# A change to a kernel

A Trainium2 kernel in Tile. Each change is traced through the code before it is run; then its result is given, and at the end why.

## The inputs

From the reference program:

~~~python
D_MODEL = 2048
BATCH = 1
SEQ = 512
DEPTH = 1
DEC_BATCH = 8
DEC_SEQ = 4
PAST_LEN = 2048
PAGE_SIZE = 128
POOL_WIDTH = D_MODEL // 2
POOL_WINDOWS = (2, 4, 8, 16)
POOL_GROUPS = len(POOL_WINDOWS)
POOL_GROUP_DIM = POOL_WIDTH // POOL_GROUPS
POOL_STATE = max(POOL_WINDOWS) - 1
N_HEADS = 16
HEAD_DIM = 64
N_KV_HEADS = 4
GQA = N_HEADS // N_KV_HEADS
ATT_WIDTH = N_HEADS * HEAD_DIM
KV_WIDTH = N_KV_HEADS * HEAD_DIM
N_KV_ROWS = 4
N_KV_PROJ = 6
BLOCK = 64
TOP_N = 16
WINDOW = 512
Q_BLOCK = 64
N_ATT_GATES = 3
SSM_WIDTH = D_MODEL // 2
SSM_GROUP_DIM = 16
SSM_GROUPS = SSM_WIDTH // SSM_GROUP_DIM
SSM_STATE = 64
DT_MIN = 0.001
DT_MAX = 0.1
N_BRANCH = 3
EPS = 1e-6
NEG = -1e30
FORCE = 1e4
IN_SPLITS = (POOL_WIDTH, POOL_WIDTH, ATT_WIDTH, N_KV_PROJ * KV_WIDTH, N_HEADS * N_ATT_GATES,
             ATT_WIDTH, SSM_WIDTH, SSM_WIDTH, N_BRANCH * D_MODEL)
D_IN = sum(IN_SPLITS)
IN_OFFSETS = tuple(int(v) for v in np.cumsum(IN_SPLITS)[:-1])
~~~

The reference program's inputs, by name, type and shape:

~~~text
x_prompt: float32 [1, 512, 2048]
x_sample: float32 [8, 4, 2048]
cache_kv: float32 [1, 160, 128, 4, 4, 64]
page_table: int32 [8, 16]
state_win_kv: float32 [1, 8, 512, 2, 4, 64]
state_pool: float32 [1, 8, 15, 1024]
state_ssm: float32 [1, 8, 2, 64, 64]
g_pre: float32 [1, 2048]
g_post: float32 [1, 2048]
w_in: float32 [1, 2048, 13872]
w_pool: float32 [1, 4, 256, 256]
pool_scale: float32 [1, 1024]
pe_cmp: float32 [1, 2, 64, 64]
w_phi: float32 [1, 2, 64, 64, 64]
lam_re: float32 [1, 64, 64]
lam_im: float32 [1, 64, 64]
log_step: float32 [1, 64]
b_re: float32 [1, 64, 64, 16]
b_im: float32 [1, 64, 64, 16]
c_re: float32 [1, 64, 16, 64]
c_im: float32 [1, 64, 16, 64]
d_skip: float32 [1, 1024]
w_glu: float32 [1, 1024, 1024]
w_br_pool: float32 [1, 1024, 2048]
w_br_nsa: float32 [1, 1024, 2048]
w_br_ssm: float32 [1, 1024, 2048]
w_out: float32 [1, 2048, 2048]
~~~

## The kernel

This version passes the check below. Parts that the changes do not touch are left out, as marked.

~~~python
from contextlib import ExitStack
import numpy as np
import concourse.bass as bass
import concourse.tile as tile
from concourse import bacc, mybir
from concourse._compat import with_exitstack
from concourse.bass_utils import run_bass_kernel_spmd
F32 = mybir.dt.float32
F32R = mybir.dt.float32r
I32 = mybir.dt.int32
AF = mybir.ActivationFunctionType
OP = mybir.AluOpType
# ... lines 13 to 16 left out
TP = 512
NB = 8
TS = 4
TOK = TP + NB * TS
HALF = TOK // 2
NEG = -1e30
EPS = 1e-6
NPAGE = 16
NPOOL = 160
def tiles(kind, *r):
    return [(kind, i) for i in range(*r)]
M_LIST = (tiles("su", 8) + tiles("pu", 8) + tiles("ag", 1) + tiles("kv", 12) + tiles("q", 8)
          + tiles("az", 8) + tiles("pz", 8) + tiles("sz", 8) + tiles("mg", 48))
def unit_list():
    units = []
    for n, (kind, i) in enumerate(M_LIST):
        units += [("in", n, 0), ("in", n, 1)]
        if kind == "pu" and i % 2:
            units.append(("pool", i // 2))
# ... lines 36 to 40 left out
UNITS = unit_list()
@with_exitstack
def kernel_body(ctx, tc, a):
    nc = tc.nc
    pe, dve, act, pool, sp = nc.tensor, nc.vector, nc.scalar, nc.gpsimd, nc.sync
    ctx.enter_context(tc.manual_schedule())
    def P(name, bufs=1, **kw):
        return tc.tile_pool(name=name, bufs=bufs, **kw)
    def R(name, bufs=1):
        return tc.tile_pool(name=name, bufs=bufs, side="right")
    dram = ctx.enter_context(P("dram", space=DR))
    consts = ctx.enter_context(P("consts"))
    wraw_p = ctx.enter_context(P("wraw", 3))
    wsp_p = ctx.enter_context(P("wsp", 4))
    ev_p = ctx.enter_context(P("ev", 2))
    psd = ctx.enter_context(P("psd", 3, space=PS))
    psb = ctx.enter_context(P("psb", 2, space=PS))
    def bank(tag, bufs):
        return psb.tile([128, 512], F32, name=tag, tag=tag, bufs=bufs)
    def drt(name, shape):
        return dram.tile(shape, F32, name=name)
    gates = drt("gates", [48, 128, TOK])
    zsil = {k: drt(k + "_sil", [8, 128, TOK]) for k in ("az", "pz", "sz")}
    ypool = drt("ypool", [8, 128, TOK])
    yatt = drt("yatt", [8, 128, TOK])
    yssm = drt("yssm", [8, 128, TOK])
# ... lines 67 to 72 left out
    qd = drt("qd", [8, 128, TOK])
    kdr = drt("kdr", [2, 2, 128, TOK])
# ... lines 75 to 77 left out
    x_p = xs.enter_context(P("x"))
    ident = consts.tile([128, 128], F32, name="ident")
    rstd = consts.tile([128, TOK], F32, name="rstd")
    gpre = consts.tile([128, 16], F32, name="gpre")
    gpost = consts.tile([128, 16], F32, name="gpost")
    pscale = consts.tile([128, 8], F32, name="pscale")
# ... lines 84 to 106 stand in the diff
        pe.matmul(ps, lhsT=l, rhs=xh, start=False, stop=False)
        pe.matmul(ps, lhsT=h, rhs=xl, start=False, stop=stop)
    deferred = []
    def later(fn):
# ... lines 111 to 184 stand in the diff
    KCP = kc_p.tile([128, 2, 17], F32, name="kcp")
    VNEW = kc_p.tile([32, 2, 2, 128], F32, name="vnew")
    QB = kc_p.tile([128, 2, 8, 4, 2, 4], F32, name="qbd")
    KN = kc_p.tile([128, 2, 2, 32], F32, name="kn")
    GQ = kc_p.tile([128, 4, 48], F32, name="gq")
    done = set()
    sub = {}
    def cols(hf):
        return slice(hf * HALF, (hf + 1) * HALF)
    def scaled(out, hf, ps):
        dve.tensor_tensor(out[:, cols(hf)], ps[:, :HALF], rstd[:, cols(hf)], op=OP.mult)
    def ev_tile(name, dt=F32, bufs=None):
        return ev_p.tile([128, TOK], dt, name=name, **({"bufs": bufs} if bufs else {}))
    def ev_kv(i, hf, ps, st):
        kind, p = divmod(i, 2)
        if hf == 0:
            st["t"] = ev_tile("e0")
        t = st["t"]
        scaled(t, hf, ps)
# ... lines 204 to 206 left out
        if kind in (2, 4):
            later(lambda: sp.dma_start(kdr[(kind - 2) // 2, p], t))
            done.add(("kv", i))
            return
        def tr():
            b = bank("o", 1)
# ... lines 213 to 215 left out
        def fin(b):
            v = ev_tile("e1")[:, :512]
            if kind < 2:
                act.activation(v.rearrange("q (h t k e) -> q t k h e", h=2, t=4, k=2),
                               b.rearrange("q (t k h e) -> q t k h e", t=4, k=2, h=2), AF.Copy)
            else:
                act.activation(v, b, AF.Copy)
            def st1():
                if kind >= 2:
                    sp.dma_start(vdr[(kind - 3) // 2, p].rearrange("q t c -> q (t c)"), v)
                    return
                for dh in range(2):
                    sp.dma_start(kvn[kind, dh, :, :, p * 64:(p + 1) * 64].rearrange("t q c -> q t c"),
                                 v[:, dh * 256:(dh + 1) * 256].rearrange("q (t c) -> q t c", t=4))
            later(st1)
            if kind >= 2:
                b2 = bank("o", 1)
                pe.transpose(b2[:32, :128], t[:, 512:544], ident)
                later(lambda: act.activation(VNEW[:, (kind - 3) // 2, p, :], b2[:32, :128], AF.Copy))
            done.add(("kv", i))
        later(tr)
    def ev_q(i, hf, ps, st):
        if hf == 0:
            st["t"] = ev_tile("e0")
        t = st["t"]
        scaled(t, hf, ps)
# ... lines 242 to 244 left out
    def ev_ag(i, hf, ps, st):
        if hf == 0:
            st["t"] = ev_tile("e0")
        t = st["t"]
        scaled(t, hf, ps)
# ... lines 250 to 252 left out
        act.activation(s[:48], t[:48], AF.Tanh, scale=0.5)
        dve.tensor_scalar(s[:48], s[:48], 0.5, 0.5, op0=OP.mult, op1=OP.add)
        def tr():
# ... lines 256 to 258 left out
            b = bank("o", 1)
            for qt in range(4):
                pe.transpose(b[:, qt * 48:(qt + 1) * 48], s[:48, qt * 128:(qt + 1) * 128], ident[:48, :48])
            later(lambda: act.activation(GQ, b[:, :192].rearrange("q (t c) -> q t c", t=4), AF.Copy))
            done.add("ag")
        later(tr)
    def ev_silu(kind, i, hf, ps, st):
        if hf == 0:
            st["t"] = ev_tile("e0")
        t = st["t"]
        scaled(t, hf, ps)
# ... lines 270 to 272 left out
        act.activation(s, t, AF.Tanh, scale=0.5)
        def fin():
            dve.scalar_tensor_tensor(t, s, 1.0, t, op0=OP.add, op1=OP.mult)
            later(lambda: sp.dma_start(zsil[kind][i], t))
        later(fin)
    def ev_mg(i, hf, ps, st):
        if hf == 0:
            st["t"] = ev_tile("e0")
        t = st["t"]
        scaled(t, hf, ps)
# ... lines 283 to 285 left out
        act.activation(s, t, AF.Tanh, scale=0.5)
        later(lambda: sp.dma_start(gates[i], s))
    def ev_su(i, hf, ps, st):
        if hf == 0:
            st["t"] = ev_tile("e0")
        t = st["t"]
        v = t[:, :512].rearrange("q (j m) -> q m j", j=8)
        n0 = HALF // 8
        if hf == 0:
            dve.tensor_tensor(v[:, :n0], ps[:, :HALF].rearrange("q (m j) -> q m j", j=8),
                              rstd[:, :HALF].rearrange("q (m j) -> q m j", j=8), op=OP.mult)
            return
        n1 = 64 - n0
        dve.tensor_tensor(v[:, n0:], ps[:, :n1 * 8].rearrange("q (m j) -> q m j", j=8),
                          rstd[:, HALF:512].rearrange("q (m j) -> q m j", j=8), op=OP.mult)
        dve.tensor_tensor(t[:, 512:].rearrange("q (t b) -> q b t", t=4),
                          ps[:, n1 * 8:HALF].rearrange("q (b t) -> q b t", b=8),
                          rstd[:, 512:].rearrange("q (b t) -> q b t", b=8), op=OP.mult)
        def fin():
# ... lines 305 to 308 left out
            done.add(("su", i))
        later(fin)
    PD = {}
    def ev_pu(i, hf, ps, st):
        pp = sub["pp"]
        w = (2, 4, 8, 16)[i // 2]
        if hf == 0:
            e = st["e"] = pp.tile([128, 527], F32, name="pe_p")
            es = st["es"] = pp.tile([128, 8, 19], F32, name="pe_s")
            sp.dma_start(es[:, :, 0:15], a["poolT"][i])
            dve.memset(e[:, :15], 0.0)
            dve.tensor_tensor(e[:, 15:15 + HALF], ps[:, :HALF], rstd[:, :HALF], op=OP.mult)
            return
        e, es = st["e"], st["es"]
        dve.tensor_tensor(e[:, 15 + HALF:], ps[:, :512 - HALF], rstd[:, HALF:512], op=OP.mult)
        dve.tensor_tensor(es[:, :, 15:], ps[:, 512 - HALF:HALF].rearrange("q (b t) -> q b t", b=8),
                          rstd[:, 512:].rearrange("q (b t) -> q b t", b=8), op=OP.mult)
# ... lines 326 to 333 left out
        bufs = [(sA, cA), (sB, cB)]
        n = 0
        while k < w:
# ... lines 337 to 344 left out
        dve.scalar_tensor_tensor(o[:, 15:], cur[:, 15:], 1.0 / w, e[:, 15:], op0=OP.mult, op1=OP.subtract)
        dve.scalar_tensor_tensor(co[:, :, 15:], cs[:, :, 15:], 1.0 / w, es[:, :, 15:],
                                 op0=OP.mult, op1=OP.subtract)
        h = pp.tile([128, TOK], F32R, name="pdh", bufs=2)
        l = pp.tile([128, TOK], F32R, name="pdl", bufs=2)
        act.activation(h[:, :512], o[:, 15:], AF.Copy)
        act.activation(h[:, 512:].rearrange("q (b t) -> q b t", b=8), co[:, :, 15:], AF.Copy)
        dve.tensor_tensor(l[:, :512], o[:, 15:], h[:, :512].bitcast(F32), op=OP.subtract)
        dve.tensor_tensor(l[:, 512:].rearrange("q (b t) -> q b t", b=8), co[:, :, 15:],
                          h[:, 512:].bitcast(F32).rearrange("q (b t) -> q b t", b=8), op=OP.subtract)
        PD[i] = (h, l)
    EV = {"kv": ev_kv, "q": ev_q, "ag": ev_ag, "su": ev_su, "pu": ev_pu, "mg": ev_mg,
          "az": lambda *v: ev_silu("az", *v), "pz": lambda *v: ev_silu("pz", *v),
# ... lines 358 to 386 stand in the diff
                h, l = (whi.pop(v), wlo.pop(v)) if half else (whi[v], wlo[v])
                for k in range(8):
                    kk = (v - u + half) * 8 + k
                    mm3(ps[:, :HALF], h[:, k], l[:, k], XH[kk][:, c], XL[kk][:, c], kk == 0, kk == 15)
        step(u, mms, lambda: EV[kind](i, half, ps, st))
    def pool_unit(u, gi):
        for md in range(2):
            ps2 = [psum(), psum()]
            def mms():
                h, l = whi[u], wlo[u]
                for hf in range(2):
                    for k in range(2):
                        xh, xl = PD[2 * gi + k]
                        mm3(ps2[hf][:, :HALF], h[:, 2 * md + k], l[:, 2 * md + k], xh[:, cols(hf)],
                            xl[:, cols(hf)], k == 0, k == 1)
            if md == 0:
                step(u, mms, None)
            else:
                mms()
            t = ev_tile("e0")
            for hf in range(2):
                dve.tensor_scalar(t[:, cols(hf)], ps2[hf][:, :HALF], pscale[:, 2 * gi + md:2 * gi + md + 1], None,
                                  op0=OP.mult)
            later(lambda t=t, i=2 * gi + md: sp.dma_start(ypool[i], t))
        whi.pop(u), wlo.pop(u)
    IDX = consts.tile([128, 128], I32, name="idx")
    PT = consts.tile([1, 128], I32, name="ptrow")
# ... lines 414 to 419 left out
            pool.indirect_dma_start(out=dst, out_offset=None, in_=a[table],
                                    in_offset=bass.IndirectOffsetOnAxis(ap=IDX[:, col:col + 1], axis=0))
    def make_idx():
        pi = consts.tile([128, 1], I32, name="pidx")
        pool.iota(pi, pattern=[[0, 1]], base=0, channel_multiplier=1)
        pf = consts.tile([128, 1], F32, name="pidxf")
# ... lines 426 to 432 stand in the diff
    def g_compress():
        with ExitStack() as s:
            cp = s.enter_context(R("cmp"))
            wphi = cp.tile([128, 2, 32, 64], F32, name="wphi")
            sp.dma_start(wphi, a["wphi"])
            ca_s = ExitStack()
            cap = ca_s.enter_context(R("ca", 2))
            jobs = [(b, k) for b in range(8) for k in range(2)]
            tiles = {}
            def fetch(n, pages):
                if n >= len(jobs):
                    return
                b, k = jobs[n]
                if n not in tiles:
# ... lines 447 to 455 stand in the diff
                for d0, d1, pgs in ((0, 16, (0, 8)), (16, 32, (8, 16))):
                    fetch(n + 1, range(*pgs))
                    for d in range(d0, d1):
                        for kv2 in range(2):
                            pe.matmul(acc_b[kv2 * 64:(kv2 + 1) * 64, :64], lhsT=wphi[:, k, d, :],
                                      rhs=t[:, :, kv2, d], start=(d == 0), stop=(d == 31))
                    yield
                act.activation(KC[:, k, b, :], acc_b[:, :64], AF.Copy)
# ... lines 464 to 466 left out
    def g_compress_prompt():
        while not all(("kv", i) in done for i in range(4)):
            yield
        yield
        with ExitStack() as s:
            cp = s.enter_context(R("cmpp"))
# ... lines 473 to 484 left out
            for k in range(2):
                b_ = bank("s", 2)
# ... lines 487 to 493 left out
                act.activation(KCP[:, k, :], b_[:, :17], AF.Copy)
                dve.tensor_scalar(KCP[:, k, :16], KCP[:, k, :16], KCP[:, k, 16:17], None, op0=OP.add)
                dve.tensor_scalar(KC[:, k], KC[:, k], KCP[:, k, 16:17], None, op0=OP.add)
    def g_ssm():
        while ("su", 7) not in done:
            yield
        s = ExitStack()
        sq = s.enter_context(R("ssm"))
        SH = sq.tile([128, 2, 32, 73], F32, name="sh")
        AR = sq.tile([128, 2, 32, 9], F32, name="apow")
        BB = sq.tile([128, 2, 32, 16], F32, name="bb")
        CC = sq.tile([128, 2, 32, 16], F32, name="cc")
        S2 = sq.tile([128, 2, 32, 8], F32, name="s2")
        X = [sq.tile([128, 8, 80], F32, name=f"x{i}") for i in range(2)]
# ... lines 508 to 514 left out
        pq = pr_s.enter_context(R("ssmp"))
# ... lines 516 to 589 left out
        dve.reciprocal(den, den)
# ... lines 591 to 597 left out
        tt(t1, t1, t2, op=OP.subtract)
# ... lines 599 to 601 left out
        def cmul(o_r, o_i, xr_, xi_, yr_, yi_, t):
            tt(o_r, xr_, yr_, op=OP.mult)
            tt(t, xi_, yi_, op=OP.mult)
            tt(o_r, o_r, t, op=OP.subtract)
# ... lines 606 to 615 left out
        A8 = sq.tile([128, 2, 2, 32], F32, name="a8")
# ... lines 617 to 622 left out
        def load_x(i):
            x = X[i % 2]
            gs = slice(8 * i, 8 * i + 8)
# ... lines 626 to 634 left out
        wp = wk_s.enter_context(R("ssmw", 2))
        load_x(0)
        W = {}
        def make_w(i):
            if i >= 8:
                return
            g = slice(4 * i, 4 * i + 4)
            w = wp.tile([128, 2, 4, 8, 16], F32, name="w")
            pr_, pi_ = AR[:, 0, g, 7::-1], AR[:, 1, g, 7::-1]
            for e, r_, x1, x2, op in ((dve, 0, 0, 1, OP.subtract), (pool, 1, 1, 0, OP.add)):
# ... lines 645 to 652 left out
        for n in range(10):
            i = n - 2
            if i >= 0:
                for r_ in range(2):
                    v = B2.pop((i, r_))[:, :288].rearrange("q (g c) -> q g c", g=4)
                    act.activation(SH[:, r_, 4 * i:4 * i + 4, 9:73], v[:, :, 0:64], AF.Copy)
                    act.activation(S2[:, r_, 4 * i:4 * i + 4, :], v[:, :, 64:72], AF.Copy)
            i = n - 1
            if 0 <= i < 8:
                x = X[i % 2]
                m1 = wp.tile([128, 2, 4, 128], F32, name="m1")
                for r_ in range(2):
                    act.activation(m1[:, r_].rearrange("q g n -> q (g n)"), B1.pop((i, r_)), AF.Copy)
                for r_ in range(2):
                    b = bank("s", 2)
# ... lines 668 to 673 left out
            if n < 8:
                w = W.pop(n)
                for r_ in range(2):
                    b = bank("t", 2)
# ... lines 678 to 680 left out
                    B1[n, r_] = b
                make_w(n + 1)
                if n < 7:
                    load_x(n + 1)
            yield
        wk_s.close()
# ... lines 687 to 694 stand in the diff
                t2_ = rp.tile([128, 2, 32], F32, name="t2")
                m(t1_, A8[:, 0], prev, op=OP.mult)
                m(t2_, A8[:, 1], prev[:, ::-1], op=OP.mult)
# ... lines 698 to 703 stand in the diff
        for r_ in range(2):
            a4r = AR[:, 0, :, 4:5].to_broadcast([128, 32, 8])
            a4i = AR[:, 1, :, 4:5].to_broadcast([128, 32, 8])
            m(t1_[:, r_], a4r, h0v[:, r_], op=OP.mult)
            m(t2_[:, r_], a4i, h0v[:, 1 - r_], op=OP.mult)
            m(t1_[:, r_], t1_[:, r_], t2_[:, r_], op=OP.subtract if r_ == 0 else OP.add)
# ... lines 710 to 718 left out
        yp = yk_s.enter_context(R("ssmy", 1))
# ... lines 720 to 727 left out
        def make_u(i):
            if i >= 8:
                return
            g = slice(4 * i, 4 * i + 4)
# ... lines 732 to 734 left out
            for e, r_, x1, x2, op in ((dve, 0, cr_, nci, OP.add), (pool, 1, nci, cr_, OP.subtract)):
# ... lines 736 to 740 left out
            for k in range(2):
                q = slice(64 * k, 64 * k + 64)
# ... lines 743 to 746 left out
        for n in range(11):
            i = n - 3
            if 0 <= i < 8:
                ys = yp.tile([128, 8, 72], F32, name="ys")
                for h in range(2):
                    act.activation(ys[:, h::2], YB.pop((i, h))[:, :288].rearrange("q (g n) -> q g n", g=4),
                                   AF.Copy)
                def st(i=i, ys=ys):
                    gs = slice(8 * i, 8 * i + 8)
                    sp.dma_start(y_p[:, :, gs, :].rearrange("l c g m -> (l c) g m"), ys[:, :, 8:72])
                    sp.dma_start(y_s[:, :, gs, :].rearrange("l c g b -> (l c) g b"), ys[0:64, :, 0:8])
                later(st)
            i = n - 2
            if 0 <= i < 8:
                x, u = X[i % 2], U.pop(i)
                for pr2 in range(2):
                    b = YB[i, pr2] = bank("s", 2)
# ... lines 764 to 768 left out
                for g2 in range(4):
                    for r_ in range(2):
                        for pr2 in range(2):
                            q = slice(pr2 * 64, pr2 * 64 + 64)
# ... lines 773 to 777 left out
            if 0 <= i < 8:
                load_x(i)
                ks = yp.tile([128, 128], F32, name="ks", bufs=2)
                act.activation(ks, KB.pop(i)[:, :128], AF.Copy)
# ... lines 782 to 789 left out
            if i < 8:
                u = U[i]
                b = KB[i] = bank("t", 2)
# ... lines 793 to 803 left out
    def g_prompt():
        while not all(("q", i) in done for i in range(8)):
            yield
        s = ExitStack()
        ap_ = s.enter_context(R("pat", 3))
        VN = ap_.tile([128, 4, 2, 2, 128], F32, name="vn", bufs=1)
        qs_s = ExitStack()
        qp = qs_s.enter_context(R("qt"))
# ... lines 812 to 814 left out
        def load_q():
            t = qp.tile([128, 512], F32, name="qt", bufs=4)
            sp.dma_start(t, qd[len(QT), :, :512])
            QT.append(t)
# ... lines 819 to 835 left out
        for k in range(2):
            q = slice(64 * k, 64 * k + 64)
# ... lines 838 to 843 left out
        b = bank("t", 2)
# ... lines 845 to 847 left out
        sc = bank("s", 2)
# ... lines 849 to 857 left out
        for pg in range(8):
            p, g = divmod(pg, 4)
            for k in range(2):
                q = slice(64 * k, 64 * k + 64)
# ... lines 862 to 872 left out
        dve.tensor_tensor(pc, pc, mx[:, :, :, None].to_broadcast([128, 4, 16, 8]), op=OP.subtract)
        act.activation(pc, pc, AF.Exp, scale=0.125)
        dve.tensor_reduce(sm, pc, axis=AX.X, op=OP.add)
        dve.reciprocal(sm, sm)
# ... lines 877 to 880 left out
        b = bank("t", 2)
# ... lines 882 to 885 left out
        act.activation(pct, b, AF.Copy)
# ... lines 887 to 890 left out
        hs = [slice(0, 64), slice(64, 128)]
# ... lines 892 to 896 left out
        def make_ks(p, br, k):
# ... lines 898 to 900 left out
            act.activation(h, t, AF.Copy)
            dve.tensor_tensor(l, t, h.bitcast(F32), op=OP.subtract)
            KS[br, k] = (h, l)
        def make_qs(pg):
            QS[pg] = []
            for k in range(2):
                t = dup(qd[pg, hs[k], :512])
                q = ap_.tile([128, 512], F32R, name=f"qs{k}", bufs=2)
                act.activation(q, t, AF.Copy)
                o = hs[1]
                dve.tensor_tensor(q[o], t[o], q[o].bitcast(F32), op=OP.subtract)
                QS[pg].append(q)
        make_qs(0)
        for n in range(4):
            make_ks(0, *divmod(n, 2))
        yield
        items = [(pg, it, n == 0, n == 4) for pg in range(8) for n, it in enumerate(L)]
        ob = {}
        st = {}
        def do_s(n):
            pg, it, _, _ = items[n]
            st[n] = [bank("s", 2) for k in range(2)]
            for br, qt, off in it:
                nk = (qt + 1) * 128
                for k in range(2):
                    for j in range(2):
                        pe.matmul(st[n][k][:, off:off + nk], lhsT=QS[pg][k][:, qt * 128:(qt + 1) * 128],
                                  rhs=KS[br, k][j][:, :nk], start=(j == 0), stop=(j == 1))
        def do_soft(n):
            pg, it, _, _ = items[n]
# ... lines 931 to 934 left out
            for k in range(2):
# ... lines 936 to 942 left out
                for j, (br, qt, off) in enumerate(it):
                    nk = (qt + 1) * 128
                    act.activation(pt[:, off:off + nk], b[:, off:off + nk], AF.Exp, scale=0.125,
                                   bias=m_[:, k, j:j + 1], accum_out=s_[:, k, j:j + 1])
# ... lines 947 to 974 left out
        def do_pv(n):
            pg, it, first, last = items[n]
# ... lines 977 to 995 left out
        at = lambda i: seq[i] if 0 <= i < len(seq) else None
# ... lines 997 to 1018 left out
    def g_decode():
# ... lines 1020 to 1089 left out
        act.activation(pc, pc, AF.Exp, scale=0.125)
# ... lines 1091 to 1114 left out
        act.activation(pct.rearrange("q r n -> q (r n)"), b[:32], AF.Copy)
# ... lines 1116 to 1122 left out
        O = bank("o", 1)
# ... lines 1124 to 1131 left out
        eb = bank("s", 2)
# ... lines 1133 to 1137 left out
        ss_ = s.enter_context(R("ds", 2))
        jobs = [(r, br) for r in range(4) for br in range(2)]
        S, ready, freed = {}, set(), [0]
        def s_gen():
            for n, (r, br) in enumerate(jobs):
                nch = 4 if br == 0 else 1
                nk = nch * 512
                while freed[0] < n - 3:
# ... lines 1146 to 1148 left out
                for c in range(nch):
                    b = bank("s", 2)
                    for b2 in range(2):
                        t = kt.pop((r, c if br == 0 else 4, b2))
# ... lines 1153 to 1158 left out
                    if c == 0:
                        bn = bank("t", 2)
# ... lines 1161 to 1172 left out
                    else:
                        act.activation(t_s[:, :512], b, AF.Copy)
# ... lines 1175 to 1179 left out
                def soft1(t_s=t_s, mx_=mx_, sm_=sm_):
                    dve.tensor_reduce(mx_, t_s, axis=AX.X, op=OP.max)
                    dve.tensor_scalar(mx_, mx_, -0.125, None, op0=OP.mult)
                    act.activation(t_s, t_s, AF.Exp, scale=0.125, bias=mx_, accum_out=sm_)
                def soft2(t_s=t_s, sm_=sm_, n=n, r=r, br=br):
                    dve.reciprocal(sm_, sm_)
# ... lines 1186 to 1189 left out
        def p_gen():
            prev, ptn = None, None
            for n, (r, br) in enumerate(jobs):
                nch = 4 if br == 0 else 1
                nk = nch * 512
                for c in range(nch):
                    while c == 0 and n not in ready and prev is None:
# ... lines 1197 to 1199 left out
                    while True:
                        go = n in ready
                        if go:
                            b = bank("t", 2)
# ... lines 1204 to 1206 left out
                            if c == 0:
                                bq = bank("s", 2)
# ... lines 1209 to 1211 left out
                        if prev is not None:
# ... lines 1213 to 1218 left out
                    act.activation(pt, b, AF.Copy)
                    if c == 0:
                        ptn = dp.tile([32, 128], F32, name="dptn")
                        act.activation(ptn, bq[:32, :128], AF.Copy)
                    prev = (n, c, pt, ptn if c == 0 else None)
            pv(*prev)
        def pv(n, c, pt, ptn):
            r, br = jobs[n]
            vs = [vt.pop((r, c if br == 0 else 4, b2)) for b2 in range(2)]
# ... lines 1228 to 1239 left out
        while gens:
# ... lines 1241 to 1247 left out
        act.activation(osb, O, AF.Copy)
        ot = bank("t", 2)
# ... lines 1250 to 1254 left out
        for k in range(2):
            q = slice(64 * k, 64 * k + 64)
# ... lines 1257 to 1265 left out
    yps = {}
    def open_y():
        yps["ld"] = ctx.enter_context(R("ld", 2))
        for n in "AB":
            yps[n] = ctx.enter_context(R("y" + n, 8))
    def split_y(br, y, scale):
        n = "B" if br in ("z", 2) else "A"
        h = yps[n].tile([128, TOK], F32R, name="yh" + n)
        l = yps[n].tile([128, TOK], F32R, name="yl" + n)
        act.activation(h, y, AF.Copy, scale=scale)
        YH[br].append(h)
        def fin():
            dve.scalar_tensor_tensor(l, y, scale, h.bitcast(F32), op0=OP.mult, op1=OP.subtract)
            YL[br].append(l)
        return fin
    def prep_y(br, src, sil):
        YH[br], YL[br] = [], []
        yz, fins = {}, []
        for k in range(10):
            if k < 8:
                y = yps["ld"].tile([128, TOK], F32, name="ly", bufs=3)
                z = yps["ld"].tile([128, TOK], F32, name="lz")
# ... lines 1288 to 1290 left out
            if fins:
                fins.pop()()
            if 0 < k < 9:
                y, z = yz.pop(k - 1)
                dve.tensor_tensor(y, y, z, op=OP.mult)
                fins.append(split_y(br, y, 0.5))
            yield
    def prep_z():
        YH["z"], YL["z"] = [], []
        yz, mid, fins = {}, [], []
        for k in range(11):
            if fins:
                fins.pop()()
            if mid:
                y, z = mid.pop()
                dve.scalar_tensor_tensor(y, z, 1.0, y, op0=OP.add, op1=OP.mult)
                fins.append(split_y("z", y, 0.5))
            if 0 < k < 9:
                y, z = yz.pop(k - 1)
                act.activation(z, y, AF.Square)
                dve.tensor_scalar(z, z, 0.044715, 1.0, op0=OP.mult, op1=OP.add)
                dve.tensor_tensor(z, z, y, op=OP.mult)
                act.activation(z, z, AF.Tanh, scale=0.7978845608028654)
                mid.append((y, z))
            if k < 8:
                y = yps["ld"].tile([128, TOK], F32, name="ly", bufs=3)
                z = yps["ld"].tile([128, TOK], F32, name="lz")
# ... lines 1318 to 1324 left out
    def g_copy():
        yield
        sp.dma_start(a["wko"], a["wkT"][:, :, :, 4:])
        yield
        sp.dma_start(a["wvo"], a["wvn"][:, 4:, :])
    def main_bg():
        yield from g_compress()
        yield from g_ssm()
        yield from g_compress_prompt()
        yield from g_prompt()
        yield from g_decode()
        att_s.close()
# ... lines 1337 to 1347 stand in the diff
                sub["pp"] = pool_side.enter_context(P("pp", 2))
                sub["icnt"] = sub["pp"].tile([128, 4, 15], F32, name="icnt", bufs=1)
                sp.dma_start(sub["icnt"], a["icnt"])
            if kind == "kv" and (i, un[2]) == (0, 0):
                pool_side.close()
            in_unit(u, un[1], un[2])
        elif un[0] == "pool":
            while pend_evac:
                pend_evac.pop(0)()
            pool_unit(u, un[1])
# ... lines 1358 to 1360 left out
    while bg:
        for g in bg[:]:
            try:
                next(g)
            except StopIteration:
                bg.remove(g)
    while pend_evac:
        pend_evac.pop(0)()
    for _ in range(3):
        old = deferred[:]
        deferred.clear()
        for fn in old:
            fn()
# ... lines 1374 to 1385 stand in the diff
        load_gate(b, m)
        ps2 = [psum(), psum()]
        def mms():
            h, l = whi.pop(u), wlo.pop(u)
            for hf in range(2):
                c = slice(hf * HALF, (hf + 1) * HALF)
                for k in range(8):
                    mm3(ps2[hf][:, :HALF], h[:, k], l[:, k], YH[b][k][:, c], YL[b][k][:, c], k == 0, k == 7)
        def evac():
            g = gt.pop((b, m))
            if b == FIRST:
                o = acc_p.tile([128, TOK], F32, name="acc")
            else:
                o = g
            for hf in range(2):
                c = slice(hf * HALF, (hf + 1) * HALF)
                dve.scalar_tensor_tensor(o[:, c], g[:, c], 1.0, ps2[hf][:, :HALF], op0=OP.add, op1=OP.mult)
            if b == FIRST:
                ACC[m] = o
            elif b != LAST:
                pool.tensor_tensor(ACC[m], ACC[m], o, op=OP.add)
            else:
                dve.tensor_tensor(o, ACC.pop(m), o, op=OP.add)
                h = yps["B"].tile([128, TOK], F32R, name="mh", tag=("yhB", "ylB")[m // 8])
                l = acc_p.tile([128, TOK], F32R, name="ml", tag="acc")
                act.activation(h, o, AF.Copy, scale=0.5)
                dve.scalar_tensor_tensor(l, o, 0.5, h.bitcast(F32), op0=OP.mult, op1=OP.subtract)
                MH[m], ML[m] = h, l
        step(u, mms, evac)
    GA, GB = 256, 288
    def glu_unit(u, m):
        ps2 = [psum(), psum()]
        cols = (slice(0, GA), slice(GA, TOK))
        def mms():
            h, l = whi.pop(u), wlo.pop(u)
            for hf in range(2):
                n = cols[hf].stop - cols[hf].start
                for k in range(8):
                    mm3(ps2[hf][:, :n], h[:, k], l[:, k], YH["z"][k][:, cols[hf]], YL["z"][k][:, cols[hf]],
                        k == 0, k == 7)
        def evac():
            t = ev_tile("e0")
            z = ev_tile("e1")
            for hf in range(2):
                n = cols[hf].stop - cols[hf].start
                act.activation(t[:, cols[hf]], ps2[hf][:, :n], AF.Tanh, scale=0.5)
            dve.tensor_tensor(z, YH["z"][m].bitcast(F32), YL["z"][m].bitcast(F32), op=OP.add)
            dve.scalar_tensor_tensor(t, t, 1.0, z, op0=OP.add, op1=OP.mult)
            o = z
            dve.tensor_scalar(o[:, :512].rearrange("q (m l) -> q l m", l=8),
                              t[:, :512].rearrange("q (l m) -> q l m", l=8), 0.5, None, op0=OP.mult)
            dve.tensor_scalar(o[:, 512:].rearrange("q (b t) -> q t b", t=4),
                              t[:, 512:].rearrange("q (t b) -> q t b", t=4), 0.5, None, op0=OP.mult)
            later(lambda: sp.dma_start(yssm[m], o))
# ... lines 1440 to 1475 stand in the diff
            if un[1:] == (0, 1):
                bg.append(prep_y(2, yssm, "sz"))
            if un[1:] == (2, 1):
                bg.append(prep_y(1, yatt, "az"))
            br_unit(u, un[1], un[2])
# ... lines 1481 to 1497 stand in the diff
    hd = []
    for p in range(2):
        for g in range(4):
            hd.append(np.concatenate([((2 * p + k) * 4 + g) * 64 + np.arange(64) for k in range(2)]))
    ssm = []
    for i in range(8):
        c, g = np.meshgrid(np.arange(2 * i, 2 * i + 2), np.arange(64), indexing="ij")
        ssm.append((g * 16 + c).reshape(-1))
    agc = []
    for j in range(3):
        for p in range(2):
            for g in range(4):
                for k in range(2):
                    agc.append(((2 * p + k) * 4 + g) * 3 + j)
    r = np.arange(128)
    return dict(hd=hd, ssm=ssm, cols={
# ... lines 1514 to 1517 left out
        "su": [su + s for s in ssm], "sz": [sz + s for s in ssm],
        "mg": [mg + 128 * i + r for i in range(48)]})
def shape_constants():
# ... lines 1521 to 1547 left out
    for g, w in enumerate((2, 4, 8, 16)):
# ... lines 1549 to 1551 left out
def blocks(w, rows, cols):
    return np.ascontiguousarray(w[np.ix_(rows, cols)])
def kernel(x_prompt, x_sample, cache_kv, page_table, state_win_kv, state_pool, state_ssm,
# ... lines 1555 to 1560 left out
    ins["xT"] = C(x.T).reshape(16, 128, TOK)
# ... lines 1562 to 1567 left out
    wd = np.empty((len(UNITS), 128, 8, 128), np.float32)
    def put(u, block):
        wd[u] = block.reshape(8, 128, 128).transpose(1, 0, 2)
    for u, un in enumerate(UNITS):
        if un[0] == "in":
            kind, i = M_LIST[un[1]]
            put(u, w_in[un[2] * 1024:(un[2] + 1) * 1024][:, cl["cols"][kind][i]])
        elif un[0] == "pool":
            g = wp[un[1]]
            put(u, np.concatenate([g[:, :128], g[:, 128:], np.zeros((512, 128), np.float32)], 0))
        elif un[0] == "br":
            put(u, brs[un[1]][:, un[2] * 128:(un[2] + 1) * 128])
        elif un[0] == "glu":
            put(u, glu[:, un[1] * 128:(un[1] + 1) * 128])
        else:
            put(u, w_out[un[2] * 1024:(un[2] + 1) * 1024, un[1] * 128:(un[1] + 1) * 128])
# ... lines 1584 to 1599 left out
    for n, v in (("gpre", g_pre), ("gpost", g_post)):
# ... lines 1601 to 1619 left out
    outs = dict(yT=(16, 128, TOK), kvT=(12, 128, TOK), wko=(8, 128, 2, 508), wvo=(8, 508, 256),
# ... lines 1621 to 1623 left out
    for n, v in ins.items():
        a[n] = nc.dram_tensor(n, v.shape, mybir.dt.from_np(v.dtype), kind="ExternalInput").ap()
    for n, s in outs.items():
        a[n] = nc.dram_tensor(n, s, F32, kind="ExternalOutput").ap()
# ... lines 1628 to 1630 left out
    y = np.asarray(r["yT"]).reshape(D, TOK).T
    yp, ys = C(y[:TP]).reshape(1, TP, D), C(y[TP:]).reshape(NB, TS, D)
    kv = np.asarray(r["kvT"]).reshape(1536, TOK).T
# ... lines 1634 to 1645 left out
~~~

## The check

Each version is built for the chip and then run in the instruction-level simulator with its race detector on. The run must end, and the outputs must be finite and agree with the reference within bounds. A version can fail by a data race, a semaphore race, a deadlock, NaN or inf, wrong values, a read of memory that it has not written, or a refusal by the build. The simulator fills memory that was never written with NaN and refuses most reads of bytes that still belong to an earlier tile. Tile gives a tile its slot at its first write; tiles of one tag take their slots in the order in which the code first writes them, while other ready work may be reordered; a deadlock over slots is found when the kernel is built. The race detector takes semaphore waits and drains, with what follows from them, as order. Queue order serves between TensorE's matmuls and transposes, except in the row-tile case below; on another engine it does not order a compute instruction's write after an earlier compute instruction's read, whatever the distance. It also counts as data races, when nothing orders them, two engines on one PSUM bank and 32-partition quadrant, reads included; two matmuls from different row tiles of one tiling mode into one bank and quadrant; and two Pool instructions in which different Q7 cores both read or both write the same 16 partitions, the cores being counted from each operand's start partition. A wait on an engine's compute instruction covers its earlier compute instructions. Most reads of SBUF or PSUM bytes last written under another tensor's name are refused, padding included.

## Change 1, to the kernel above

~~~diff
--- before.py
+++ after.py
@@ -84,23 +84,27 @@
     ones = consts.tile([128, 128], F32, name="ones")
     epsb = consts.tile([128, 1], F32, name="epsb")
     raw, whi, wlo = {}, {}, {}
+    lo_eng = [dve]
     nload = [0]
-    def w_load():
-        u = nload[0]
+    def w_load(u=None):
+        if u is None:
+            u = nload[0]
+            nload[0] += 1
         if u >= len(UNITS):
             return
-        nload[0] += 1
         t = wraw_p.tile([128, 8, 128], F32, name="wr")
         sp.dma_start(t, a["wd"][u])
         raw[u] = t
     def w_split(u):
         if u >= len(UNITS):
             return
+        if u in whi:
+            return
         hi = wsp_p.tile([128, 8, 128], F32R, name="whi")
         lo = wsp_p.tile([128, 8, 128], F32R, name="wlo")
         r = raw.pop(u)
         act.activation(hi, r, AF.Copy)
-        dve.tensor_tensor(lo, r, hi.bitcast(F32), op=OP.subtract)
+        lo_eng[0].tensor_tensor(lo, r, hi.bitcast(F32), op=OP.subtract)
         whi[u], wlo[u] = hi, lo
     def mm3(ps, h, l, xh, xl, start, stop):
         pe.matmul(ps, lhsT=h, rhs=xh, start=start, stop=False)
@@ -111,74 +115,93 @@
         deferred.append(fn)
     bg = []
     state = {"u": 0}
-    def step(u, mms, evac):
+    def run_deferred():
         old = deferred[:]
         deferred.clear()
         for fn in old:
             fn()
+    def step(u, mms, evac):
+        run_deferred()
         for g in bg[:]:
             try:
                 next(g)
             except StopIteration:
                 bg.remove(g)
-        while pend_evac and u > 1:
+        while pend_evac and u > 5:
             pend_evac.pop(0)()
+            if u == 6:
+                run_deferred()
         w_split(u + 2)
         w_load()
         mms()
         if evac is not None:
             pend_evac.append(evac)
     pend_evac = []
-    w_load()
     xr_s = ExitStack()
-    xr_p = xr_s.enter_context(P("xr", 3))
-    XH, XL = [], []
+    xr_p = xr_s.enter_context(P("xr"))
+    XH, XL, XR = [], [], []
+    w_load(0)
     sp.dma_start(gpre, a["gpre"])
+    for k in range(0, 16, 2):
+        t = xr_p.tile([128, 2, TOK], F32, name=f"xr{k}")
+        sp.dma_start(t, a["xT"][k:k + 2].rearrange("k q t -> q k t"))
+        XR += [t[:, 0], t[:, 1]]
+        if k in (0, 6):
+            w_load({0: 2, 6: 1}[k])
     dve.memset(ones, 1.0 / D)
     dve.memset(epsb, EPS)
-    accs = [xr_p.tile([128, TOK], F32, name=f"sqacc{i}", bufs=1) for i in range(2)]
-    for k in range(16):
-        t = xr_p.tile([128, TOK], F32, name="xr")
-        sp.dma_start(t, a["xT"][k])
-        if k in (3, 8):
-            w_load()
+    def x_split(k):
         h = x_p.tile([128, TOK], F32R, name=f"xh{k}")
         l = x_p.tile([128, TOK], F32R, name=f"xl{k}")
-        act.activation(h, t, AF.Copy, scale=gpre[:, k:k + 1])
-        dve.scalar_tensor_tensor(l, t, gpre[:, k:k + 1], h.bitcast(F32), op0=OP.mult, op1=OP.subtract)
-        if k < 2:
-            act.activation(accs[k], t, AF.Square)
-        else:
-            s = xr_p.tile([128, TOK], F32, name="sq", bufs=2)
-            act.activation(s, t, AF.Square)
-            (pool if k % 2 else dve).tensor_tensor(accs[k % 2], accs[k % 2], s, op=OP.add)
+        act.activation(h, XR[k], AF.Copy, scale=gpre[:, k:k + 1])
+        dve.scalar_tensor_tensor(l, XR[k], gpre[:, k:k + 1], h.bitcast(F32), op0=OP.mult, op1=OP.subtract)
         XH.append(h)
         XL.append(l)
-        if k in (1, 9):
-            w_split(k // 8)
-    w_load()
+    w_split(0)
+    for k in range(16):
+        x_split(k)
+        if k == 0:
+            w_split(2)
+            w_load(3)
+            w_load(4)
+        if k == 8:
+            w_split(1)
+            w_load(5)
+        if k == 10:
+            w_split(3)
+            w_load(6)
+    nload[0] = 7
     for nm, t in (("ident", ident), ("gpost", gpost), ("pscale", pscale)):
         sp.dma_start(t, a[nm])
-    def rms_finish(acc_ts, tmp_pool):
-        v = tmp_pool.tile([128, TOK], F32, name="rv", bufs=1)
-        s = tmp_pool.tile([128, TOK], F32, name="rs", bufs=1)
+    def rms_half(hf, acc_ts, tmp_pool):
+        v = tmp_pool.tile([128, HALF], F32, name="rv", bufs=1)
+        s = tmp_pool.tile([128, HALF], F32, name="rs", bufs=1)
+        p = bank("s", 2)
+        c = slice(hf * HALF, (hf + 1) * HALF)
+        for n, t in enumerate(acc_ts):
+            pe.matmul(p[:, :HALF], lhsT=ones, rhs=t, start=(n == 0), stop=(n == len(acc_ts) - 1))
+        act.activation(s, p[:, :HALF], AF.Sqrt, bias=epsb)
+        dve.tensor_scalar(v, p[:, :HALF], EPS, None, op0=OP.add)
+        r = rstd[:, c]
+        dve.reciprocal(r, s)
+        dve.tensor_tensor(s, r, r, op=OP.mult)
+        dve.tensor_tensor(s, s, v, op=OP.mult)
+        dve.tensor_scalar(s, s, -0.5, 1.5, op0=OP.mult, op1=OP.add)
+        dve.tensor_tensor(r, r, s, op=OP.mult)
+    def first_squares():
+        accs = [xr_p.tile([128, TOK], F32, name=f"sqacc{i}") for i in range(2)]
+        for k in range(16):
+            if k < 2:
+                act.activation(accs[k], XR[k], AF.Square)
+            else:
+                s = xr_p.tile([128, TOK], F32, name="sq", bufs=3)
+                act.activation(s, XR[k], AF.Square)
+                (pool if k % 2 else dve).tensor_tensor(accs[k % 2], accs[k % 2], s, op=OP.add)
+        return accs
+    def first_stats(accs):
         for hf in range(2):
-            p = bank("s", 2)
-            c = slice(hf * HALF, (hf + 1) * HALF)
-            for n, t in enumerate(acc_ts):
-                pe.matmul(p[:, :HALF], lhsT=ones, rhs=t[:, c], start=(n == 0), stop=(n == len(acc_ts) - 1))
-            act.activation(s[:, c], p[:, :HALF], AF.Sqrt, bias=epsb)
-            dve.tensor_scalar(v[:, c], p[:, :HALF], EPS, None, op0=OP.add)
-            r = rstd[:, c]
-            dve.reciprocal(r, s[:, c])
-            dve.tensor_tensor(s[:, c], r, r, op=OP.mult)
-            dve.tensor_tensor(s[:, c], s[:, c], v[:, c], op=OP.mult)
-            dve.tensor_scalar(s[:, c], s[:, c], -0.5, 1.5, op0=OP.mult, op1=OP.add)
-            dve.tensor_tensor(r, r, s[:, c], op=OP.mult)
-    def first_stats():
-        rms_finish(accs, xr_p)
+            rms_half(hf, [t[:, hf * HALF:(hf + 1) * HALF] for t in accs], xr_p)
         xr_s.close()
-    pend_evac.append(first_stats)
     att_s = ExitStack()
     kc_p = att_s.enter_context(P("kc", side="right"))
     KC = kc_p.tile([128, 2, 8, 64], F32, name="kc")
@@ -358,29 +381,31 @@
           "sz": lambda *v: ev_silu("sz", *v)}
     def psum():
         return psd.tile([128, 512], F32, name="d")
+    def first_tiles():
+        ps = [[psum(), psum()], [psum(), bank("t", 2)]]
+        for half in range(2):
+            w = [(whi.pop(v), wlo.pop(v)) for v in (half, 2 + half)]
+            for k in range(8):
+                kk = half * 8 + k
+                for n in range(2):
+                    for hf in range(2):
+                        mm3(ps[n][hf][:, :HALF], w[n][0][:, k], w[n][1][:, k], XH[kk][:, cols(hf)],
+                            XL[kk][:, cols(hf)], kk == 0, kk == 15)
+            w_split(4 + half)
+            w_load()
+            if half == 0:
+                accs = first_squares()
+        for n in range(2):
+            st = {}
+            for hf in range(2):
+                pend_evac.append(lambda n=n, hf=hf, st=st: EV["su"](M_LIST[n][1], hf, ps[n][hf], st))
+        return accs
     def in_unit(u, n, half):
         kind, i = M_LIST[n]
-        if n == 0:
-            if half == 0:
-                in_unit.ps = [psum(), psum()]
-            ps2 = in_unit.ps
-            def mms():
-                h, l = whi.pop(u), wlo.pop(u)
-                for k in range(8):
-                    for hf in range(2):
-                        kk = half * 8 + k
-                        mm3(ps2[hf][:, :HALF], h[:, k], l[:, k], XH[kk][:, cols(hf)], XL[kk][:, cols(hf)],
-                            kk == 0, kk == 15)
-            def evac():
-                st = {}
-                for hf in range(2):
-                    EV[kind](i, hf, ps2[hf], st)
-            step(u, mms, evac if half else None)
-            return
         if half == 0:
             in_unit.st = {}
         st = in_unit.st
-        ps = psum()
+        ps = psum() if n != 2 else bank("to"[half], 2 - half)
         c = cols(half)
         def mms():
             for v in (u - half, u - half + 1):
@@ -426,7 +451,7 @@
         dve.tensor_copy(pf, pi)
         sp.dma_start(PT, a["pt"])
         sp.dma_start(IDX, a["pt"].to_broadcast([128, 128]))
-        f = xr_p.tile([128, 128], F32, name="idxf", bufs=1)
+        f = consts.tile([128, 128], F32, name="idxf", bufs=1)
         dve.tensor_copy(f, IDX)
         dve.tensor_scalar(f, f, 128.0, pf, op0=OP.mult, op1=OP.add)
         dve.tensor_copy(IDX, f)
@@ -447,9 +472,11 @@
                     tiles[n] = cap.tile([128, 16, 256], F32, name="ca")
                 for pg in pages:
                     gather(tiles[n][:, pg, :], f"c{k}", b * 16 + pg)
-            fetch(0, range(16))
-            for _ in range(5):
-                yield
+            fetch(0, range(8))
+            yield
+            fetch(0, range(8, 16))
+            yield
+            yield
             for n, (b, k) in enumerate(jobs):
                 t = tiles[n].rearrange("q g (m k e) -> q (g m) k e", m=4, k=2)
                 acc_b = bank("s", 2)
@@ -687,8 +714,9 @@
         rk_s = ExitStack()
         rp = rk_s.enter_context(R("ssmr", 2))
         m = dve.tensor_tensor
-        for c0 in range(0, 64, 8):
-            for c in range(c0, c0 + 8):
+        lo_eng[0] = pool
+        for c0 in range(0, 64, 6):
+            for c in range(c0, min(64, c0 + 6)):
                 prev = SH[:, :, :, 8 + c]
                 nxt = SH[:, :, :, 9 + c]
                 t1_ = rp.tile([128, 2, 32], F32, name="t1")
@@ -698,6 +726,7 @@
                 m(t1_, t1_, t2_, op=OP.add)
                 m(nxt, nxt, t1_, op=OP.add)
             yield
+        lo_eng[0] = dve
         t1_ = rp.tile([128, 2, 32, 8], F32, name="h41", bufs=1)
         t2_ = rp.tile([128, 2, 32, 8], F32, name="h42", bufs=1)
         h0v = SH[:, :, :, 0:8]
@@ -1337,11 +1366,17 @@
         open_y()
         yield from prep_y(0, ypool, "pz")
         yield from prep_z()
-    bg.append(main_bg())
-    bg.append(g_copy())
+    accs = first_tiles()
     u = 0
     pool_side = ExitStack()
     for u, un in enumerate(UNITS):
+        if u < 4:
+            continue
+        if u == 5:
+            first_stats(accs)
+        if u == 6:
+            bg.append(main_bg())
+            bg.append(g_copy())
         if un[0] == "in":
             kind, i = M_LIST[un[1]]
             if kind == "pu" and i == 0 and un[2] == 0:
@@ -1374,12 +1409,13 @@
     xs.close()
     acc_p = ctx.enter_context(P("accp", 17))
     lg_p = ctx.enter_context(P("lgp", 3))
-    xo_p = ctx.enter_context(P("xo", 12))
+    xo_p = ctx.enter_context(P("xo", 24))
     gt = {}
     def load_gate(b, m):
         t = lg_p.tile([128, TOK], F32, name="lg")
         sp.dma_start(t, gates[b * 16 + m])
         gt[b, m] = t
+    OUT_U = len(UNITS) - 32
     ACC, MH, ML = {}, {}, {}
     FIRST, LAST = 0, 1
     def br_unit(u, b, m):
@@ -1440,36 +1476,51 @@
         step(u, mms, evac)
     OUT, XO = {}, []
     def load_xo():
-        if len(XO) < 16:
-            XO.append(xo_p.tile([128, TOK], F32, name="xo"))
-            sp.dma_start(XO[-1], a["xT"][len(XO) - 1])
+        if len(XO) < 32:
+            half, m = divmod(len(XO), 16)
+            XO.append(xo_p.tile([128, HALF], F32, name="xo"))
+            sp.dma_start(XO[-1], a["xT"][m, :, half * HALF:(half + 1) * HALF])
+    ps_acc = {}
     def out_unit(u, m, half):
-        if half == 0:
-            out_unit.ps = [psum(), psum()]
-        ps2 = out_unit.ps
+        ps = psum()
+        c = cols(half)
+        v0 = OUT_U + 2 * m
         def mms():
-            h, l = whi.pop(u), wlo.pop(u)
-            for hf in range(2):
-                c = slice(hf * HALF, (hf + 1) * HALF)
+            for v in (v0, v0 + 1):
+                h, l = (whi.pop(v), wlo.pop(v)) if half else (whi[v], wlo[v])
                 for k in range(8):
-                    kk = half * 8 + k
-                    mm3(ps2[hf][:, :HALF], h[:, k], l[:, k], MH[kk][:, c], ML[kk][:, c], kk == 0, kk == 15)
+                    kk = (v - v0) * 8 + k
+                    mm3(ps[:, :HALF], h[:, k], l[:, k], MH[kk][:, c], ML[kk][:, c], kk == 0, kk == 15)
         def evac():
-            o = yps["A"].tile([128, TOK], F32, name="yo", tag=("yhA", "ylA")[m // 8])
-            OUT[m] = o
-            sq_ = yps["ld"].tile([128, TOK], F32, name="lz")
-            for hf in range(2):
-                c = slice(hf * HALF, (hf + 1) * HALF)
-                dve.tensor_copy(o[:, c], ps2[hf][:, :HALF])
-                act.activation(sq_[:, c], ps2[hf][:, :HALF], AF.Square)
+            if half == 0:
+                OUT[m] = yps["A"].tile([128, TOK], F32, name="yo", tag=("yhA", "ylA")[m // 8])
+            act.activation(OUT[m][:, c], ps[:, :HALF], AF.Copy, scale=gpost[:, m:m + 1])
+            sq_ = yps["ld"].tile([128, HALF], F32, name="lz")
+            act.activation(sq_, ps[:, :HALF], AF.Square)
             if m == 0:
-                OUT["acc"] = yps["ld"].tile([128, TOK], F32, name="ly", bufs=3)
-                pool.tensor_copy(OUT["acc"], sq_)
+                ps_acc[half] = yps["ld"].tile([128, HALF], F32, name="ly", bufs=3)
+                dve.tensor_copy(ps_acc[half], sq_)
+            elif m < 15:
+                dve.tensor_tensor(ps_acc[half], ps_acc[half], sq_, op=OP.add)
             else:
-                pool.tensor_tensor(OUT["acc"], OUT["acc"], sq_, op=OP.add)
+                ps_acc["last"] = sq_
             if m < 12:
                 load_xo()
-        step(u, mms, evac if half else None)
+        step(u, mms, evac)
+    def finish(half):
+        while pend_evac:
+            pend_evac.pop(0)()
+        rms_half(half, [ps_acc[half], ps_acc["last"]], ev_p)
+    def normalize(half):
+        c = cols(half)
+        for m in range(16):
+            t = OUT[m][:, c]
+            e = pool if m % 3 == 2 else dve
+            e.tensor_tensor(t, t, rstd[:, c], op=OP.mult)
+            e.tensor_tensor(t, t, XO[half * 16 + m], op=OP.add)
+            (sp if m % 2 else act).dma_start(a["yT"][m, :, c], t)
+            if half == 0:
+                load_xo()
     for u in range(first_tail, len(UNITS)):
         un = UNITS[u]
         if un[0] == "br":
@@ -1481,17 +1532,15 @@
         elif un[0] == "glu":
             glu_unit(u, un[1])
         else:
-            out_unit(u, un[1], un[2])
-    while pend_evac:
-        pend_evac.pop(0)()
-    rms_finish([OUT["acc"]], ev_p)
-    for m in range(16):
-        t = OUT[m]
-        dve.scalar_tensor_tensor(t, t, gpost[:, m:m + 1], rstd, op0=OP.mult, op1=OP.mult)
-        e = pool if m % 3 == 2 else dve
-        e.tensor_tensor(t, t, XO[m], op=OP.add)
-        (sp if m % 2 else act).dma_start(a["yT"][m], t)
-        load_xo()
+            if un[1] == 14 and un[2] == 0:
+                w_split(u + 3)
+            m, half = un[1:] if un[1] < 14 else ((14, 0), (15, 0), (14, 1), (15, 1))[u - len(UNITS) + 4]
+            out_unit(u, m, half)
+            if (m, half) == (14, 1):
+                finish(0)
+    normalize(0)
+    finish(1)
+    normalize(1)
 def col_lists():
     off = np.cumsum([0, 1024, 1024, 1024, 1536, 48, 1024, 1024, 1024, 6144])
     pu, pz, q, kv, ag, az, su, sz, mg = off[:9]
~~~

### Trace

1. The hunks in order.
- Weights: `w_load(u=None)` takes an explicit unit, `w_split` skips a unit already in `whi`, and the low part runs on `lo_eng[0]`. Tags `wr` (3 slots), `whi` and `wlo` (4 each).
- Start: `run_deferred` is split out and evacuation is gated at `u > 5`. Pool `xr` has eight `[128,2,TOK]` tiles, two `sqacc`, three `sq` and half-size `rv`/`rs`.
- `first_tiles` computes units 0-3 in three `d` banks and one `t` bank. Unit n=2 uses `t` and `o`.
- `idxf` moves to `consts`, and the page fetch for job 0 is split.
- SSM recurrence: chunks of 6, with `lo_eng` set to pool meanwhile.
- Main loop: skips u<4, statistics at u=5, background from u=6.
- Tail: `xo` has 24 half tiles, `out_unit` works by column half, the last four units are reordered, and `finish` and `normalize` go by half.

2. Raw slots. The loads go 0, 2, 1, 3, 4, 5, 6. Loads 0, 2, 1 fill the three slots. `w_split(0)` and `w_split(2)` precede `w_load(3)` and `w_load(4)`. Split 1 precedes load 5 and split 3 precedes load 6. `nload[0] = 7`. In `first_tiles`, split 4 precedes load 7 and split 5 precedes load 8. At u=4 units 6, 7, 8 are outstanding; split 6 precedes load 9. Later each step splits u+2 and then loads u+5, so three are outstanding and each new load waits on a split already emitted. No cycle.

3. Split slots. The order is 0, 2, 1, 3, 4, 5, 6, 7. Split 4 needs a slot of 0 or 2, whose matmuls (half 0) are emitted before it. Split 5 takes the other. Split 6 at u=4 and split 7 at u=5 take those of 1 and 3, used in half 1. At u=5 the live set is 4, 5, 6, 7, exactly four. At u=6 split 8 follows the pops of 4 and 5. Closed.

4. Are the weights of `first_tiles` the right ones? `for v in (half, 2 + half)` gives units 0 and 2, then 1 and 3: n=0 and n=1 with K half `half`, as `put` stores them. `kk = half * 8 + k` covers 0..15, start only at 0 and stop at 15. Each of the four groups has its own bank, so no `first_mm` clears another's bits; the Trainium skill's PSUM page puts that clearing at one whole bank by quadrant.

5. PSUM: d has 3, t 2, s 2, o 1, which is 8 banks. `first_tiles` takes d, d, d, t. u=4 gives `bank("t", 2)`, the second t. u=5 gives `bank("o", 1)`. `first_stats` takes both s. u=6 needs a d, and its release is the n=0 evacuation, which step(6) emits before `mms()`. The first background trip at u=6 prints only weights, page fetches and a yield before that. No bank is wanted before its release is emitted.

6. Do the six evacuations overrun `e0` (2 slots)? They run n0h0, n0h1, n1h0, n1h1, n2h0, n2h1, with `run_deferred()` after each. `fin` of n=0 runs after n0h1, and anything it defers once more runs after n1h0. n=2 is the third `e0`, so its predecessor's readers are emitted. Lines 305 to 308 are left out, but one further level of deferral is covered. `st=st` and `n=n` are bound per lambda. Closed.

7. Is `rstd` ready? `first_stats(accs)` is emitted at u=5, all evacuations at u=6. `accs` come from XR: k=0,1 written by Square, and k=2..15 added on alternating engines into `accs[k % 2]`. Tile orders these. The second `rms_half` reuses `rv`/`rs` after the first's readers are emitted. `xr_s.close()` follows the last read, and `pp` on the left opens only at u=16.

8. x 69632, wraw 12288, wsp 32768, about 5 KiB of constants, the visible ev tags about 11 KiB and kc about 10 KiB, with xr: 8·4352 + 2·2176 + 3·2176 + 2·1088 = 47872 B, give roughly 189000 B at the start, against about 208 KiB. The compress pools open only at u=6, after the close. Some ev tags are left out, but over 20 KB remain. Later: `idxf` +512 B, `rv`/`rs` in ev smaller by about 2 KiB, and xo 24·1088 = 12·2176. No material growth.

9. The page gathers start at u=6; the indirect ones read `IDX`, which lies in `consts`, not `idxf`. `consts` stays open. The call of `make_idx` is left out. `fetch(0, range(8))` makes the tile and `range(8, 16)` fills the rest before job 0's matmuls. All 16 pages are written.

10. SSM loop: c0 = 0, 6, ..., 60, the last chunk being 60..63. `9 + c` reaches 72 in a width of 73. `lo_eng[0] = pool` affects only `w_split`: SBUF operands, all starting at partition 0, so each Q7 core keeps its own 16 partitions. The Trainium skill's GPSIMD page bars PSUM, and none is touched. Whether the builder objects to an F32R output on Pool is the remaining doubt; nothing printed says so. Tile orders the alternating writers of `wlo`.

11. The background starts later and takes three more trips in the recurrence. Could it be unfinished at the tail? The `while bg` loop then drains it, followed by evacuations and three rounds of deferred work. `ypool` and `pz` are produced long before. The exact trip count is left out; no failure follows from the printed lines.

12. `out_unit`, first trip: u=OUT_U needs whi OUT_U and OUT_U+1, the second split one step earlier. All MH are needed now; step drains the last `br` evacuation before `mms()`. At half 1 the live set is v0..v0+3, four slots.

13. Last four, L = len(UNITS). Before u=L-4, splits reach L-3, and raw holds L-2 and L-1. `w_split(u + 3)` splits L-1 and step splits L-2; both slots were popped at L-5. u=L-3 runs (15,0) with L-2 and L-1; `if u in whi` skips the repeat. u=L-2 runs (14,1) and pops L-4 and L-3; u=L-1 runs (15,1). Each key exists when it is read.

14. Is `ps_acc["last"]` right at `finish(0)`? Evacuation (15,0) runs in step(L-2). `finish(0)` then drains (14,1), which writes the other `lz` slot and adds into `ps_acc[1]`. So "last" is (15,0). In `finish(1)` the (15,1) square takes the older `lz` slot, whose reader, the half-0 statistics matmul, is already emitted. Sums cover m=0..14 plus 15.

15. Values: OUT = ps·gpost, squares from raw ps, then ·rstd + x, the same product as before. `AF.Copy` with a column scale is the form used for `h` in `x_split`.

16. XO: 24 loads in evacuations (m<12, two halves). `normalize(0)` loads indices 24..31, each after the add that frees XO[0..7]. `XO[half * 16 + m]` matches `divmod(len(XO), 16)`. `normalize(0)` touches columns 0..271 only; evacuation (15,1) writes 272..543 afterwards. Both halves reach `yT`.

17. Weighing. No step reached a failure. The riskiest new access is the out-of-order split of L-1 into four full slots, closed by the pops at L-5 and by `if u in whi`. Residual doubt lies in Pool writing F32R and in the left-out background counts. The forecast is a pass.

Verdict before the run: it passes the check (chance of passing: 82 in 100).

### Result

The version passed the check.

## Why change 1 passed

A near version deadlocked:

~~~text
DeadlockException: Deadlock detected!
Tile xo_28545 (needed by I-28546, InstDMACopy from kernel.py::1481) is waiting for a slot of tag 'xo' (without tag= or offset=, a tile's tag is its name) of pool 'xo' (bufs=12); all of that tag's slots are held by xo_26745, xo_26866, xo_26987, xo_27108, xo_27229, xo_27350, xo_27471, xo_27592, xo_27713, xo_27834, xo_27955, xo_28076.
If the tiles on a line above must be live at the same time, raise bufs= for their tag or give some of them another tag.
  line 1676, in kernel: with tile.TileContext(nc) as tc:
~~~

From that version to this one:

~~~diff
--- before.py
+++ after.py
@@ -1410,5 +1410,5 @@
     acc_p = ctx.enter_context(P("accp", 17))
     lg_p = ctx.enter_context(P("lgp", 3))
-    xo_p = ctx.enter_context(P("xo", 12))
+    xo_p = ctx.enter_context(P("xo", 24))
     gt = {}
     def load_gate(b, m):
@@ -1477,7 +1477,8 @@
     OUT, XO = {}, []
     def load_xo():
-        if len(XO) < 16:
-            XO.append(xo_p.tile([128, TOK], F32, name="xo"))
-            sp.dma_start(XO[-1], a["xT"][len(XO) - 1])
+        if len(XO) < 32:
+            half, m = divmod(len(XO), 16)
+            XO.append(xo_p.tile([128, HALF], F32, name="xo"))
+            sp.dma_start(XO[-1], a["xT"][m, :, half * HALF:(half + 1) * HALF])
     ps_acc = {}
     def out_unit(u, m, half):
@@ -1504,5 +1505,5 @@
             else:
                 ps_acc["last"] = sq_
-            if half and m < 12:
+            if m < 12:
                 load_xo()
         step(u, mms, evac)
@@ -1517,5 +1518,5 @@
             e = pool if m % 3 == 2 else dve
             e.tensor_tensor(t, t, rstd[:, c], op=OP.mult)
-            e.tensor_tensor(t, t, XO[m][:, c], op=OP.add)
+            e.tensor_tensor(t, t, XO[half * 16 + m], op=OP.add)
             (sp if m % 2 else act).dma_start(a["yT"][m, :, c], t)
             if half == 0:
~~~

The `xo` slots could most easily have broken. `load_xo` is called in the evacuations for `m < 12` in both halves, so 24 half tiles fill `bufs=24`: XO[0..15] for half 0 and XO[16..23] for half 1. In `normalize(0)` the add reads `XO[half * 16 + m]` before `load_xo()` runs. XO[m] has no later reader, so loads 24..31 take the slots freed by XO[0..7].

The near version had 12 full-width tiles. Both halves read each one through `XO[m][:, c]`, so the add in `normalize(0)` was not the last reader. The thirteenth load, issued inside `normalize(0)`, needed a slot whose remaining reader stands in `normalize(1)`, emitted later. The message lists exactly twelve holders of tag `xo` and one waiting DMA, `I-28546`.

The message shows the rule: a tile holds its slot until its accesses are done. As the section on the check says, a deadlock over slots is found when the kernel is built. Splitting the residual by column half ends each tile's life in its own pass. The space is unchanged: 24 tiles of 1088 B equal 12 of 2176 B, 26112 B.

On a chip. No chip run of this version is shown, and a pass in the simulator leaves that open.

The trace in hindsight. The forecast was right. Step 16 decided it: it counted 24 loads in the evacuations, then 24..31 "each after the add that frees XO[0..7]", which is what the near version lacked. Step 17 ranked the early split of L-1 as riskiest instead; its slot argument in step 13 also holds on recount. The pass settles for the checker the doubt in step 10, Pool writing an F32R output, and the trip count left open in step 11. Steps 6, 8, 9 and 11 leaned partly on left-out lines (the body of `fin`, further ev tags, the call of `make_idx`, background trips).

To carry over. When an output pass is split by column halves, check for each preloaded tile whether the first pass holds its last read; under `tc.manual_schedule()`, as here, loads issued in that pass and read in it deadlock if every slot of their tag is held by a tile also read in the second pass, behind those first-pass reads on its engine's queue.
